# A change to a kernel

A Trainium2 kernel in raw Bass. Each change is traced through the code before it is run; then its result is given, and at the end why.

## The inputs

From the reference program:

~~~python
D_MODEL = 1024
BATCH = 1
SEQ = 256
DEPTH = 1
N_META = 16
BLOCK = 128
PAD_FRONT = BLOCK - N_META
N_HEADS = 8
QK_NOPE = 64
QK_ROPE = 32
V_DIM = 64
Q_LORA = 256
KV_LORA = 128
ROPE_THETA = 10000.0
ATTN_SCALE = (QK_NOPE + QK_ROPE) ** -0.5
ATTN_WIDTH = N_HEADS * V_DIM
CONV_DIM = 512
CONV_GROUPS = 8
CONV_W = 3
MIX_WIDTH = ATTN_WIDTH + CONV_DIM
IN_COLS = Q_LORA + KV_LORA + QK_ROPE + 3 * CONV_DIM
SPLITS = [Q_LORA, Q_LORA + KV_LORA, Q_LORA + KV_LORA + QK_ROPE,
          Q_LORA + KV_LORA + QK_ROPE + CONV_DIM, Q_LORA + KV_LORA + QK_ROPE + 2 * CONV_DIM]
N_GROUPS = 4
EXPERTS_PER_GROUP = 8
N_EXPERTS = N_GROUPS * EXPERTS_PER_GROUP
TOP_K = 2
D_FF = 256
EPS = 1e-6
NEG_INF = -1e30
CHUNK = 64
Q_BLOCK = 128
DA_HEADS = 4
DA_HEAD_DIM = 64
DA_V_DIM = 2 * DA_HEAD_DIM
DA_WIDTH = DA_HEADS * DA_V_DIM
ALIBI_MAX = 8.0
RET_HEADS = 4
RET_QK_DIM = 64
RET_V_DIM = 128
RET_WIDTH = RET_HEADS * RET_V_DIM
MIX_WIDTH_2 = DA_WIDTH + RET_WIDTH
DA_V_COLS = DA_WIDTH
def setup_inputs(seed=0):
    out = dict(first_inputs(seed))
    for name, value in second_inputs(seed + 1).items():
        if name != "x":
            out[name + "_2"] = value
    return out
def setup_inputs(seed=0):
    import zlib
    import numpy as np
    out = dict(_drawn_inputs(seed))
    spreads = {}
    factors = {'b_group_router': 3.972,
     'attn_norm_g_2': 2.908,
     'da_lambda_q2_2': 7.501,
     'da_lambda_k2_2': 5.629,
     'da_subln_g_2': 7.81,
     'ffn_norm_g_2': 3.974,
     'router_group_b_2': 8.0,
     'router_expert_b_2': 8.0,
     'final_norm_g_2': 8.045,
     'da_lambda_q1_2': 8.0}
    for name, (base, spread) in spreads.items():
        noise = np.random.default_rng([zlib.crc32(name.encode()), seed]).standard_normal(out[name].shape)
        drawn = base * np.exp(spread * noise) if base else spread * noise
        out[name] = __import__('jax').numpy.asarray(drawn.astype(out[name].dtype))
    for name, factor in factors.items():
        out[name] = (out[name] * factor).astype(out[name].dtype)
    return out
~~~

## The kernel

This version passes the check below. Parts that the changes do not touch are left out, as marked.

~~~python
from contextlib import ExitStack
import numpy as np
import concourse.bass as bass
from concourse import mybir
ALU = mybir.AluOpType
ACT = mybir.ActivationFunctionType
F32 = mybir.dt.float32
I32 = mybir.dt.int32
F32R = mybir.dt.float32r
AX = mybir.AxisListType.X
P = 128
D = 1024
KC = D // P
TOK = 256
TT = TOK // P
META = 16
COLS = META + TOK
EPS = 1e-6
NEG = -1e30
HEADS, NOPE, ROPE, VD = 8, 64, 32, 64
QK = NOPE + ROPE
QL, KVL = 256, 128
# ... lines 23 to 26 left out
DH = 4
DD = 64
DV = 128
LAMBDA_INIT = 0.2
LN_GAMMA = [float(np.log1p(-np.exp2(-5.0 - h))) for h in range(DH)]
# ... lines 32 to 37 stand in the diff
CH = 2048
def stream_of_phase_one(t):
# ... lines 40 to 82 left out
def two_block_kernel(nc, t, out):
    ctx = ExitStack()
    with ctx:
        def sb(name, shape, dt=F32):
            return ctx.enter_context(nc.sbuf_tensor(name, shape, dt))
# ... lines 88 to 107 left out
        def ev(name):
            name = SHARED[name][0] if name in SHARED else name
            if name not in events:
                events[name] = ctx.enter_context(nc.semaphore(name))
            return events[name]
# ... lines 113 to 119 left out
        xT = sb("xT", [P, KC, COLS])
        gain_row = sb("gain_row", [P, D])
        ident = sb("ident", [P, P])
        ones = sb("ones", [P, P])
        before = sb("before", [P, P])
        gk = sb("gk", [P, 4, KC])
        gq = sb("gq", [P, 2])
        gkv = sb("gkv", [P, 1])
        rows = sb("rows", [21, P])
        cols = sb("cols", [P, 21])
# ... lines 130 to 135 stand in the diff
        rounds_i = sb("rounds_i", [P, 2], I32)
        small = sb("small", [P, 640])
        ps = ctx.enter_context(nc.psum_tensor("ps", [P, 8, 512], F32))
# ... lines 139 to 153 left out
        tiny = carve(small)
# ... lines 155 to 186 left out
        r_c = tiny(1)
        slot_weight = tiny(1)
        ahead = tiny(3)
# ... lines 190 to 192 left out
        r_gm = tiny(2, 4)
        r_pen = tiny(2, 4)
# ... lines 195 to 205 stand in the diff
        kr = a(3, ROPE, start=1152)
        cqT = a(2, TOK)
# ... lines 208 to 213 left out
        pr = a(2, 4, COLS)
# ... lines 215 to 222 left out
        rtmp = a(HEADS, ROPE)
        mask = a(COLS)
# ... lines 225 to 232 stand in the diff
        y = m(D)
        wonehot = m(TT, P)
        comb = m(TT, EXPERTS)
        posm = m(TT, EXPERTS)
        routed = m(TT, EXPERTS)
        mask1 = m(TT, EXPERTS)
# ... lines 239 to 266 stand in the diff
        on_da = qdT.rearrange("p h t -> p (h t)").rearrange("p (t n) -> p t n", t=TT)
        on_r = kdT.rearrange("p h t -> p (h t)").rearrange("p (t n) -> p t n", t=TT)
# ... lines 269 to 273 left out
        chunk_used = ev("chunk_used")
        phase_one = stream_of_phase_one(t)
        phase_two = stream_of_phase_two(t)
        moes = [
            dict(tag="m1", gate=t["w_gate"], up=t["w_up"], down=t["w_down"], ff=256, gains=1),
            dict(tag="m2", gate=t["expert_w_gate_2"], up=t["expert_w_up_2"], down=t["expert_w_down_2"], ff=512,
                 gains=3),
        ]
        TURN = {"m1": 1, "m2": 2}
        EARLIER = {"m1": 0, "m2": PAIRS}
        n = len(phase_one)
        for cfg, after in zip(moes, (phase_two, [])):
# ... lines 286 to 300 left out
        def extra_rounds(eng, tag):
# ... lines 302 to 304 left out
            first = eng.value_load(rounds_i[0:1, 0:1], min_val=0, max_val=MAX_ROUNDS - 1)
# ... lines 306 to 308 left out
        def _(sp):
            def load(n0, spec, turn, per_turn):
                src, shape = spec
# ... lines 312 to 320 left out
            for cfg, rest in zip(moes, (phase_two, [])):
# ... lines 322 to 335 left out
                extra, earlier_x = extra_rounds(sp, tag)
# ... lines 337 to 357 left out
        def _(pool):
            def keep_where(v, op, fill, base, pattern, mult):
                return pool.affine_select(out=v, in_=v, compare_op=op, fill=fill, base=base, pattern=pattern,
                                          channel_multiplier=mult)
            pool.memset(ident[:, :], 0.0).then_inc(ev("g0"), 1)
            pool.memset(ones[:, :], 1.0).then_inc(ev("tables_ready"), 1)
# ... lines 364 to 366 left out
            keep_where(ident[:, :], ALU.not_equal, 1.0, 0, [[-1, P]], 1).then_inc(ev("tables_ready"), 1)
            keep_where(before[:, :], ALU.is_ge, 0.0, -1, [[1, P]], -1).then_inc(ev("tables_ready"), 1)
# ... lines 369 to 374 stand in the diff
            for j, name in enumerate(("pre_ffn_norm", "attn_norm_g_2", "ffn_norm_g_2")):
                pool.dma_start(gk[:, j + 1, :], t[name][0].rearrange("(p c) -> p c", c=KC))\
# ... lines 377 to 386 left out
            for j, name in enumerate(("da_lambda_q1_2", "da_lambda_q2_2", "da_lambda_k1_2", "da_lambda_k2_2")):
                pool.dma_start(lams[:, j, :], t[name].broadcast_to([P, DD])).then_inc(ev("lams_in"), 16)
            def squares_sum(src, dst, waits, tag, done):
                n = 0 if tag == "conv" else 2 * CC - 2
                for c in range(CC):
# ... lines 392 to 396 left out
                    if c:
                        add = pool.tensor_tensor(dst, dst, sq[:, 2, :], ALU.add)
# ... lines 399 to 407 left out
            def split_tokens(tag):
                for tt in range(TT):
                    pool.wait_ge(ev("xs_ready"), {"m1": 4, "m2": 8}[tag] + tt)
                    pool.tensor_copy(xs_high[:, tt, :].bitcast(F32R), xs[:, tt, :]).then_inc(ev("xs_high"), 1)
                    pool.wait_ge(ev("xs_high"), 2 * TURN[tag] - 1 + tt)
                    pool.tensor_tensor(xs_low[:, tt, :].bitcast(F32R), xs[:, tt, :], xs_high[:, tt, :], ALU.subtract)\
                        .then_inc(ev("xs_low"), 1)
            pool.wait_ge(*nth("mixed1", TT))
            pool.iota(dist_i, pattern=[[-1, TOK]], base=P, channel_multiplier=1).then_inc(ev("dist_i_ready"), 1)
            split_tokens("m1")
            pool.wait_ge(ev("dist_ready"), 1)
            pool.iota(dist_i, pattern=[[1, TOK]], base=0, channel_multiplier=-1).then_inc(ev("lag_i_ready"), 1)
            pool.wait_ge(ev("decay_raw"), DH)
            keep_where(decay, ALU.is_ge, 0.0, 0, [[0, DH], [1, TOK]], -1).then_inc(ev("decay_ready"), 1)
            split_tokens("m2")
        def products_done(cfg, n, j, sfx=""):
            if sfx:
                return ev(f"{cfg['tag']}_x_used"), n * cfg["per"] + j
            return chunk_used, n * cfg["per"] + (cfg["base"] + j)
# ... lines 427 to 433 stand in the diff
                act.activation(hT[:, 0:ff // P, :], ps[:, 6, 0:ff].rearrange("p (c s) -> p c s", s=P), ACT.Copy)\
# ... lines 435 to 454 stand in the diff
        def moe_vector(dve, cfg, chain):
            tag, ff, per = cfg["tag"], cfg["ff"], cfg["per"]
            ups = KC * ff // CH * 4
            def expert_cols(v, pair):
                return v[:, :, bass.ds(2 * pair, 2)].unsqueeze(3).broadcast_to([P, TT, 2, CAP])
            def slots():
# ... lines 461 to 473 stand in the diff
                dve.tensor_tensor(four(wonehot), expert_cols(posm, pair), slots(), ALU.is_equal)\
                    .then_inc(ev(f"wraw{sfx}"), 1)
# ... lines 476 to 488 stand in the diff
                dve.tensor_tensor(hs[:, 0:ff], sil[:, 0:ff], ps[:, 5, 0:ff], ALU.mult).then_inc(ev(f"h{sfx}"), 1)
            def take_scatter(n, sfx=""):
                dve.wait_ge(ev(f"scatp{sfx}"), n + 1)
                dve.tensor_reduce(slot_weight, ps[:, 7, 0:256], AX, ALU.max).then_inc(ev(f"scat{sfx}"), 1)
                dve.tensor_scalar(scat.bitcast(F32R), ps[:, 7, 0:256].rearrange("p (t s) -> p t s", s=P), 0.0, None,
                                  ALU.is_gt)\
                    .then_inc(ev(f"scat{sfx}"), 1)
            def take_y(n, sfx=""):
                dve.wait_ge(ev(f"y0p{sfx}"), n + 1)
                dve.wait_ge(ev(f"scat{sfx}"), n * 2 + 2)
                dve.tensor_scalar(y[:, 0:512], ps[:, 6, :], slot_weight, None, ALU.mult).then_inc(ev(f"y0{sfx}"), 1)
                for half in range(2):
                    v, high, low = (u_[:, 512 * half:512 * half + 512] for u_ in (y, y_high, y_low))
                    dve.wait_ge(ev(f"y{half}{sfx}"), n + 1)
# ... lines 503 to 576 stand in the diff
                        j += 2
                return j
            def turn_hidden(n, sfx=""):
                pe.wait_ge(ev(f"h{sfx}"), n + 1)
                for c in range(fc):
                    tr = pe.transpose(ps[:, 6, c * P:(c + 1) * P], hs[:, c:ff:fc], ident[:, :])
                tr.then_inc(ev(f"hTp{sfx}"), 1)
            def turn_weights(n, sfx=""):
                pe.wait_ge(ev(f"wonehot{sfx}"), n + 1)
                for tt in range(TT):
                    tr = pe.transpose(ps[:, 7, tt * P:(tt + 1) * P], wonehot[:, tt, :], ident[:, :])
                tr.then_inc(ev(f"scatp{sfx}"), 1)
            def down(get, used, j, n, sfx=""):
                pe.wait_ge(ev(f"hT{sfx}"), n + 1)
                for c0 in range(0, fc, 2):
                    chunks = get(j, (2, D))
                    for half in range(2):
                        if half == 1 and c0 == 0:
                            pe.wait_ge(ev(f"scat{sfx}"), n * 2 + 2)
                        for k in range(2):
                            for e in range(2):
                                mm = pe.matmul(ps[CAP * e:CAP * e + CAP, 6 + half, :],
                                               hT[:, c0 + k, CAP * e:CAP * e + CAP],
                                               chunks[e][:, k, 512 * half:512 * half + 512],
                                               start=(c0 + k == 0), stop=(c0 + k == fc - 1), skip_group_check=True)
                                if half == 1 and k == 1:
                                    mm.then_inc(used, 1)
                        if half == 0 and c0 + 2 == fc:
                            mm.then_inc(ev(f"y0p{sfx}"), 1)
                    j += 2
            def scatter(n, half, first, last, sfx=""):
                pe.wait_ge(ev(f"y_parts{sfx}"), n * 4 + (2 * half + 2))
                for part, v in enumerate((y_high, y_low)):
                    for tt in range(TT):
                        mm = pe.matmul(ps[:, 2 * tt + half, :], scat[:, tt, :].bitcast(F32R),
# ... lines 612 to 618 stand in the diff
                        views = []
                        for e in range(2):
                            slot, lap = (n0 + j + e) % RING, (n0 + j + e) // RING
                            pe.wait_ge(landed[slot], turn * (16 * (2 * per // RING)) + 16 * (lap + 1))
# ... lines 623 to 657 stand in the diff
            pe.wait_ge(ev("rounds"), TURN[tag])
# ... lines 659 to 684 stand in the diff
            def over(v, n):
                return v.unsqueeze(2).broadcast_to([P, TT, n])
            def first_of(values, top, hit, ids, lowest, mask_out, n):
                chain(dve.tensor_tensor(hit, values, over(top, n), ALU.is_ge))
                chain(dve.scalar_tensor_tensor(hit, hit, -64.0, ids, ALU.mult, ALU.add))
                chain(dve.tensor_reduce(lowest, hit, AX, ALU.min))
# ... lines 691 to 696 stand in the diff
            dve.tensor_tensor(r_gd, A, over(r_gmax, GROUPS), ALU.subtract).then_inc(ev("router_diff"), 1)
# ... lines 698 to 707 left out
            chain(dve.scalar_tensor_tensor(em, mask1, -2e30, em, ALU.mult, ALU.add))
            chain(dve.tensor_reduce(r_m2, em, AX, ALU.max))
# ... lines 710 to 715 stand in the diff
            dve.wait_ge(ev("router_exp"), 2 * TURN[tag])
# ... lines 717 to 722 left out
            chain(dve.tensor_tensor(comb, comb, e_t, ALU.add))
# ... lines 724 to 734 stand in the diff
            chain(dve.tensor_reduce(rnd[:, 3:4], rnd[:, 0:3], AX, ALU.add))
            dve.tensor_copy(rounds_i[:, TURN[tag] - 1:TURN[tag]], rnd[:, 3:4]).then_inc(ev("rounds"), 1)
        def route_scalar(act, tag):
            act.wait_ge(ev("router_pe"), 3 * TURN[tag] - 2)
            act.activation(lgT[0:36, :], ps[0:36, 6, 0:TOK], ACT.Identity, bias=br[:, :]).then_inc(ev("lgT"), 1)
            act.wait_ge(ev("router_diff"), 2 * TURN[tag] - 1)
            act.activation(r_ge, r_gd, ACT.Exp).then_inc(ev("router_exp"), 1)
            act.wait_ge(ev("router_diff"), 2 * TURN[tag])
            act.activation(r_e, r_dd, ACT.Exp).then_inc(ev("router_exp"), 1)
        def logits(pe, tag, tt):
            pe.wait_ge(ev("wr"), 32 * TURN[tag])
# ... lines 746 to 771 left out
        def mean_square(act, tag, tt, src, junk, wait, parts=P):
# ... lines 773 to 778 left out
        def one_over(dve, tag, tt, chain, parts=P):
# ... lines 780 to 814 left out
        def take_last_turned(act, tag, g):
            act.wait_ge(ev("turned"), STAGES_TURNED[tag] + 4)
            for k in range(4, KC):
                act.activation(xT[:, k, META + P:COLS], ps[:, TURN_BANKS[tag][3], (k - 4) * P:(k - 3) * P], ACT.Copy,
                               scale=gk[:, g, k:k + 1]).then_inc(ev("xT_scalar"), 1)
# ... lines 820 to 830 left out
        def _(act):
# ... lines 832 to 901 left out
            act.activation(fine_root, ps[:, 1, 0:4], ACT.Sqrt, bias=eps).then_inc(ev("fine_root"), 1)
            act.wait_ge(ev("fine_r"), 1)
            act.wait_ge(*nth("pcp", 2))
            for tt in range(TT):
                for half in range(2):
                    act.activation(mix[:, tt, 512 * half:512 * half + 512], ps[:, 2 + 2 * tt + half, :],
                                   ACT.Copy, scale=fine_r[:, 0, tt:tt + 1]).then_inc(ev("mixc"), 1)
# ... lines 909 to 912 left out
            act.dma_start(gain_row[:, :], t["post_ffn_norm"].broadcast_to([P, D])).then_inc(ev("gain_row"), 16)
# ... lines 914 to 929 stand in the diff
            for tt in range(TT):
# ... lines 931 to 938 left out
            for c in range(DH):
                act.wait_ge(*nth("kdp", c + 1))
                act.activation(kdT[:, c, :], ps[:, 4 + c, 0:TOK], ACT.Copy).then_inc(ev("kd_ready"), 1)
# ... lines 942 to 962 left out
            for tt in range(TT):
                for kind, bank in ((0, 1 + 2 * tt), (1, 2 + 2 * tt)):
# ... lines 965 to 971 left out
                    act.activation(hroot[:, tt, 4 * kind:4 * kind + 4], hss[:, tt, 4 * kind:4 * kind + 4], ACT.Sqrt,
                                   bias=eps).then_inc(ev("hroot"), 1)
# ... lines 974 to 993 left out
        def _(dve):
            count = [0]
            def chain(ins):
                count[0] += 1
                ins.then_inc(ev("vector_chain"), 1)
                dve.wait_ge(ev("vector_chain"), count[0])
# ... lines 1000 to 1010 left out
            take_first_turned(dve, 0)
# ... lines 1012 to 1020 stand in the diff
            chain(dve.tensor_scalar(turns_, ang, float(1 / (2 * np.pi)), None, ALU.mult))
            chain(dve.tensor_scalar(turns_, turns_, ROUNDER, None, ALU.add))
            chain(dve.tensor_scalar(turns_, turns_, ROUNDER, None, ALU.subtract))
            for part in (TWO_PI_HI, TWO_PI_MID, TWO_PI_LO):
                chain(dve.scalar_tensor_tensor(ang, turns_, -part, ang, ALU.mult, ALU.add))
# ... lines 1026 to 1033 stand in the diff
            chain(dve.tensor_copy(cs[:, :, half:ROPE], cs[:, :, 0:half]))
            dve.wait_ge(ev("zroot"), 1)
# ... lines 1036 to 1052 left out
            for tile in range(3):
                parts, bank, at = (P, tile, QL + KVL) if tile < TT else (META, 2, KVL)
# ... lines 1055 to 1075 left out
            for kb in range(3):
                parts = P if kb < 2 else META
                dve.wait_ge(*nth("vp", kb + 1))
                dve.tensor_copy(vtok[0:parts, kb, :], ps[0:parts, [6, 7, 0][kb], :]).then_inc(ev("v_ready"), 1)
            for c in range(CC):
# ... lines 1081 to 1083 left out
                dve.wait_ge(ev("u_ready"), c + 1)
                chain(dve.tensor_scalar(conv[:, c, :], u[:, c, META - 2:COLS - 2], cols[:, c:c + 1], None, ALU.mult))
# ... lines 1086 to 1092 stand in the diff
                if g >= 2:
                    dve.wait_ge(ev("pTp"), g - 1)
# ... lines 1095 to 1126 left out
            for tt in range(TT):
                dve.wait_ge(*nth("pap", tt + 1))
                part = mix[:, tt, :].rearrange("p (a b) -> p a b", a=2)
                dve.scalar_tensor_tensor(part, ps[:, (6, 0)[tt]:(8, 2)[tt], :], fine_r[:, 1, tt:tt + 1], part,
                                         ALU.mult, ALU.add).then_inc(ev("mixa"), 1)
# ... lines 1132 to 1136 left out
                dve.tensor_tensor(h[:, tt, :], h[:, tt, :], mix[:, tt, :], ALU.add).then_inc(ev("mixed1"), 1)
                one_over(dve, "n1", tt, chain)
# ... lines 1139 to 1150 stand in the diff
            chain(dve.tensor_copy(decay[:, 0, P:TOK], dist[:, P:TOK]))
            chain(dve.scalar_tensor_tensor(dist[:, P:TOK], decay[:, 0, P:TOK], -1.0, decay[:, 0, P:TOK], ALU.mult, ALU.max))
# ... lines 1153 to 1157 left out
            dve.tensor_copy(dist, dist_i).then_inc(ev("lag_ready"), 1)
            dve.wait_ge(ev("lams_in"), 64)
            chain(dve.tensor_tensor(lams[:, 0:2, :], lams[:, 0:2, :], lams[:, 2:4, :], ALU.mult))
# ... lines 1161 to 1166 stand in the diff
                one_over(dve, "o2", tt, chain)
                chain(dve.scalar_tensor_tensor(xs[:, tt, :].rearrange("p (a b) -> p a b", a=2), ps[:, 2 * tt:2 * tt + 2, :],
                                               rstd[:, tt:tt + 1], gain_row[:, :].rearrange("p (a b) -> p a b", a=2),
                                               ALU.mult, ALU.mult))
                dve.tensor_tensor(h[:, tt, :], h[:, tt, :], xs[:, tt, :], ALU.add).then_inc(ev("h_two"), 1)
# ... lines 1172 to 1176 left out
            for c in range(DH):
                dve.wait_ge(*nth("qdp", c + 1))
                dve.tensor_copy(qdT[:, c, :], ps[:, c, 0:TOK]).then_inc(ev("qd_ready"), 1)
# ... lines 1180 to 1210 left out
            for tt in range(TT):
                for kind, bank in ((0, 1 + 2 * tt), (1, 2 + 2 * tt)):
# ... lines 1213 to 1218 left out
                    last = dve.tensor_tensor(hd, ps[:, bank, :].rearrange("p (h e) -> p h e", h=DH),
                                             r_.unsqueeze(2).broadcast_to([P, DH, DV]), ALU.mult)
                    if kind:
                        chain(last)
                        dve.wait_ge(*nth("gr_ready", tt + 1))
                        last = dve.tensor_tensor(dst, dst, gr[:, tt, :], ALU.mult)
# ... lines 1225 to 1237 left out
            for tt in range(TT):
                hv = h[:, tt, :].rearrange("p (a b) -> p a b", a=2)
                dve.tensor_tensor(hv, ps[:, 2 * tt:2 * tt + 2, :], hv, ALU.add).then_inc(ev("h_four"), 1)
# ... lines 1241 to 1245 left out
        @block.tensor
        def _(pe):
# ... lines 1248 to 1254 stand in the diff
                for tile in range(3):
                    parts, lo, c0 = (P, META + tile * P, 0) if tile < TT else (META, 0, QL)
# ... lines 1257 to 1261 left out
                mm.then_inc(chunk_used, 1)
# ... lines 1263 to 1306 left out
            for kb in range(3):
                parts = P if kb < 2 else META
# ... lines 1309 to 1341 left out
            def weigh_values(g):
# ... lines 1343 to 1360 left out
                for hh in range(4):
                    head = h0 + hh
                    half = NOPE * (head % 2)
# ... lines 1364 to 1536 left out
_OUTS = [((1, 256, 1024), 'float32')]
# ... lines 1538 to 1548 left out
    shape, dtype = _OUTS[0]
# ... lines 1550 to 1553 left out
~~~

## The check

Each version is built for the chip and then run in the instruction-level simulator with its race detector on. The run must end, and the outputs must be finite and agree with the reference within bounds. A version can fail by a data race, a semaphore race, a deadlock, NaN or inf, wrong values, a read of memory that it has not written, or a refusal by the build. The simulator fills memory that was never written with NaN and refuses most reads of bytes that still belong to an earlier tile.

## Change 1, to the kernel above

~~~diff
--- before.py
+++ after.py
@@ -32,6 +32,7 @@
 SLOPES = [float(np.exp2(-8.0 * (h + 1) / DH)) for h in range(DH)]
 GROUPS, PER_GROUP, EXPERTS = 4, 8, 32
 CAP = 64
+SLOTS = 2 * TOK
 PAIRS = EXPERTS // 2
 MAX_ROUNDS = TOK // CAP
 RING = 12
@@ -130,6 +131,9 @@
         lams = sb("lams", [P, 4, DD])
         iota_i = sb("iota_i", [P, CAP], I32)
         iota = sb("iota", [P, CAP])
+        from_one = sb("from_one", [P, SLOTS])
+        first_slot = sb("first_slot", [P, EXPERTS + 1])
+        starts_i = sb("starts_i", [P, EXPERTS], I32)
         slot_no = sb("slot_no", [P, CAP])
         wr = sb("wr", [P, KC, 36])
         br = sb("br", [36, 1])
@@ -195,11 +199,13 @@
         hss = tiny(2, 8)
         hroot = tiny(2, 8)
         hrs = tiny(2, 8)
+        top8 = tiny(TT, 8)
         pos_i = sb("pos_i", [P, 4], I32)
         with nc.sbuf_tensor("work", [P, 17664], F32) as work:
             pass
-        sb("under_parts", [P, 10240])
-        parts = sb("parts", [P, 2 * D + TT * P + 2 * TT * D + TT * 2 * P])
+        UNDER = 12288
+        sb("under_parts", [P, UNDER])
+        parts = sb("parts", [P, 2 * TT * D + TT * SLOTS])
         a = carve(work)
         zq = a(3, 384)
         sq = a(3, TOK, start=0)
@@ -225,8 +231,10 @@
         pT = qs.rearrange("p t h d -> p (t h d)").rearrange("p (k h c) -> p k h c", k=3, h=4)
         meta = attnT.rearrange("p c t -> p (c t)")[0:META, :]
         metan = conv.rearrange("p c t -> p (c t)")[0:META, :]
+        from_one_i = pr.rearrange("p a b c -> p (a b c)")[:, 0:SLOTS].bitcast(I32)
         m = carve(work)
-        xgT = m(KC, 2 * P)
+        xgP = m(KC, SLOTS + CAP)
+        xg2 = m(2, KC, P)
         sil = m(512)
         hs = m(512)
         hT = m(4, P)
@@ -239,28 +247,29 @@
         mask2 = m(TT, EXPERTS)
         em = m(TT, EXPERTS)
         e_t = m(TT, EXPERTS)
-        lg = m(TT, 36)
-        assert 2048 + 512 * 3 + 1024 + 256 + 7 * 64 + 72 <= 5632
-        lgT = m(TOK, start=17664 - TOK)
+        slot_of = m(TT, EXPERTS)
+        bias = m(DH, TOK)
+        decay = m(DH, TOK)
+        dist = m(TOK)
+        assert 4608 + 2048 + 1536 + 1024 + 256 + 8 * 64 + 2048 + 256 <= UNDER
+        lg = m(TT, 36, start=KC * (SLOTS + CAP))
+        lgT = m(TOK)
+        dist_i = y[:, 0:TOK].bitcast(I32)
         exact = carve(parts)
-        y_high = exact(D)
+        xs_high = exact(TT, D)
+        xs_low = exact(TT, D)
+        onehot = exact(TT, SLOTS)
+        y_high = exact(D, start=0)
         y_low = exact(D)
         scat = exact(TT, P)
-        xs_high = exact(TT, D)
-        xs_low = exact(TT, D)
-        onehot = exact(TT, 2 * P)
-        assert 10240 + parts.shape[1] <= 17664 - TOK
+        assert UNDER + parts.shape[1] <= 17664
+        spare = (xT[:, :, :].rearrange("p c t -> p (c t)")[:, 0:CH], work[:, 14592:14592 + CH])
         b = carve(work)
-        bias = b(DH, TOK, start=5632)
-        decay = b(DH, TOK)
-        dist = b(TOK)
-        dist_i = work[:, 5632 + 2048 + 256:5632 + 2048 + 512].bitcast(I32)
-        spare = (xT[:, :, :].rearrange("p c t -> p (c t)")[:, 0:CH], work[:, 8192:8192 + CH])
-        qdT = b(DH, TOK, start=8192)
+        qdT = b(DH, TOK, start=5120)
         kdT = b(DH, TOK)
         rT = b(4, TOK)
         vda = b(TT, 512)
-        vr = b(TT, 512)
+        vr = b(TT, 512, start=UNDER)
         gr = b(TT, 512)
         sd1 = b(8, TOK)
         sd0 = b(8, P)
@@ -369,6 +378,7 @@
             keep_where(mask, ALU.is_ge, NEG, META + P, [[-1, COLS]], 1).then_inc(ev("tables_ready"), 1)
             pool.iota(iota_i[:, :], pattern=[[1, CAP]], base=0, channel_multiplier=0).then_inc(ev("tables_ready"), 1)
             pool.iota(pos_i[:, 3:4], pattern=[[1, 1]], base=0, channel_multiplier=1).then_inc(ev("tables_ready"), 1)
+            pool.iota(from_one_i, pattern=[[1, SLOTS]], base=1, channel_multiplier=0).then_inc(ev("tables_ready"), 1)
             for j in range(ROPE // 2):
                 f = np.float32(1.0) / np.float32(10000.0) ** np.float32(2.0 * j / ROPE)
                 pool.memset(freq[:, j:j + 1], float(f)).then_inc(ev("tables_ready"), 1)
@@ -427,7 +437,20 @@
         def moe_scalar(act, cfg):
             tag, ff, per = cfg["tag"], cfg["ff"], cfg["per"]
             gates = KC * ff // CH * 2
-            def pair(n, m, sfx=""):
+            turn = TURN[tag] - 1
+            def take_gathered(f):
+                act.wait_ge(ev("gathered"), KC * turn + f + 1)
+                act.activation(xgP[:, f, 0:SLOTS], ps[:, 4 + f % 4, :], ACT.Copy, scale=gk[:, cfg["gains"], f:f + 1])\
+                    .then_inc(ev("xgP_odd"), 1)
+            def window(e):
+                return bass.ds(act.value_load(starts_i[0:1, bass.ds(e, 1)], min_val=0, max_val=SLOTS), CAP)
+            def bring(pair, buf, done):
+                for e in range(2):
+                    act.activation(xg2[:, buf, :, CAP * e:CAP * e + CAP], xgP[:, :, window(2 * pair + e)], ACT.Copy)\
+                        .then_inc(done, 1)
+            def pair(n, m, sfx="", bring_next=None):
+                if bring_next is not None:
+                    bring(*bring_next, ev("xg"))
                 act.wait_ge(*products_done(cfg, m, gates, sfx))
                 act.activation(sil[:, 0:ff], ps[:, 4, 0:ff], ACT.Silu).then_inc(ev(f"sil{sfx}"), 1)
                 act.wait_ge(ev(f"hTp{sfx}"), n + 1)
@@ -435,20 +458,34 @@
                     .then_inc(ev(f"hT{sfx}"), 1)
                 act.wait_ge(*products_done(cfg, m, per, sfx))
                 act.activation(y[:, 512:1024], ps[:, 7, :], ACT.Copy, scale=slot_weight).then_inc(ev(f"y1{sfx}"), 1)
+            take_gathered(1)
+            take_gathered(3)
+            act.wait_ge(ev("placed"), 5 * TURN[tag])
+            second = window(1)
+            for half in range(2):
+                act.wait_ge(ev("xgP_even"), 4 * turn + 2 * half + 2)
+                act.wait_ge(ev("xgP_odd"), 4 * turn + 2 * half + 2)
+                act.activation(xg2[:, 0, 4 * half:4 * half + 4, CAP:2 * CAP], xgP[:, 4 * half:4 * half + 4, second],
+                               ACT.Copy).then_inc(ev("xg"), 1)
+                if half == 0:
+                    take_gathered(5)
+                    take_gathered(7)
+            first = EARLIER[tag]
             for p0, turns in LOOPS:
-                first = EARLIER[tag] + p0
                 if turns == 1:
                     for k in range(2):
-                        pair(first + k, p0 + k)
+                        pair(first + p0 + k, p0 + k, "", (p0 + k + 1, (k + 1) % 2) if p0 + k + 1 < PAIRS else None)
                 else:
                     with act.Fori(0, turns) as i:
                         for k in range(2):
-                            pair(i * 2 + (first + k), i * 2 + (p0 + k))
+                            pair(i * 2 + (first + p0 + k), i * 2 + (p0 + k), "", (i * 2 + (p0 + k + 1), (k + 1) % 2))
             act.wait_ge(ev("rounds"), TURN[tag])
             extra, earlier_x = extra_rounds(act, tag)
             with act.If(extra > 0):
                 with act.Fori(0, extra) as r:
+                    act.wait_ge(ev(f"{tag}_slots"), r * 3 + 3)
                     with act.Fori(0, PAIRS) as q:
+                        bring(q, 0, ev("xg_x"))
                         pair(earlier_x * 2 + (r * PAIRS + q), r * PAIRS + q, "_x")
             act.activation(ahead[:, TURN[tag] - 1:TURN[tag]], eps, ACT.Sqrt)
             act.wait_ge(ev("experts_summed"), earlier_x * 2 + extra * PAIRS + TURN[tag])
@@ -461,13 +498,6 @@
                 return slot_no[:, :].unsqueeze(1).unsqueeze(1).broadcast_to([P, TT, 2, CAP])
             def four(v):
                 return v.rearrange("p t (e s) -> p t e s", e=2)
-            def build_onehot(q, g, sfx=""):
-                if not isinstance(g, int) or g > 0:
-                    dve.wait_ge(ev(f"xgp{sfx}"), g * 4)
-                dve.tensor_tensor(onehot.bitcast(F32R).rearrange("p t (e s) -> p t e s", e=4),
-                                  posm[:, :, bass.ds(4 * q, 4)].unsqueeze(3).broadcast_to([P, TT, 4, CAP]),
-                                  slot_no[:, :].unsqueeze(1).unsqueeze(1).broadcast_to([P, TT, 4, CAP]), ALU.is_equal)\
-                    .then_inc(ev(f"onehot{sfx}"), 1)
             def build_weighted(pair, n, sfx=""):
                 if not isinstance(n, int) or n > 0:
                     dve.wait_ge(ev(f"scatp{sfx}"), n)
@@ -476,13 +506,10 @@
                 dve.wait_ge(ev(f"wraw{sfx}"), n + 1)
                 dve.tensor_tensor(four(wonehot), four(wonehot), expert_cols(comb, pair), ALU.mult)\
                     .then_inc(ev(f"wonehot{sfx}"), 1)
-            def take_gathered(g, sfx=""):
-                for b in range(4):
-                    dve.wait_ge(ev(f"xgp{sfx}"), g * 4 + (b + 1))
-                    gain = gk[:, cfg["gains"], 2 * b:2 * b + 2].unsqueeze(2).broadcast_to([P, 2, 2 * P])
-                    dve.tensor_tensor(xgT[:, 2 * b:2 * b + 2, :],
-                                      ps[:, 6 + b % 2, :].rearrange("p (c s) -> p c s", s=2 * P),
-                                      gain, ALU.mult).then_inc(ev(f"xg{sfx}"), 1)
+            def take_gathered(f):
+                dve.wait_ge(ev("gathered"), KC * (TURN[tag] - 1) + f + 1)
+                dve.tensor_scalar(xgP[:, f, 0:SLOTS], ps[:, 4 + f % 4, :], gk[:, cfg["gains"], f:f + 1], None, ALU.mult)\
+                    .then_inc(ev("xgP_even"), 1)
             def hidden(n, m, sfx=""):
                 dve.wait_ge(ev(f"sil{sfx}"), n + 1)
                 dve.wait_ge(*products_done(cfg, m, ups, sfx))
@@ -503,74 +530,71 @@
                     dve.tensor_copy(high.bitcast(F32R), v).then_inc(ev(f"y_parts{sfx}"), 1)
                     dve.wait_ge(ev(f"y_parts{sfx}"), n * 4 + (2 * half + 1))
                     dve.tensor_tensor(low.bitcast(F32R), v, high, ALU.subtract).then_inc(ev(f"y_parts{sfx}"), 1)
-            def two_pairs(q, last):
-                for odd in range(2):
-                    p = q * 2 + odd
-                    n = q * 2 + (EARLIER[tag] + odd)
-                    build_weighted(p, n)
-                    if odd and not last:
-                        build_onehot(q + 1, q + (EARLIER[tag] // 2 + 1))
-                    hidden(n, p)
-                    if odd and not last:
-                        take_gathered(q + (EARLIER[tag] // 2 + 1))
-                    take_scatter(n)
-                    take_y(n)
-            build_onehot(0, EARLIER[tag] // 2)
+            def one_pair(p, n):
+                build_weighted(p, n)
+                hidden(n, p)
+                take_scatter(n)
+                take_y(n)
+            for f in range(0, KC, 2):
+                take_gathered(f)
+            if tag == "m2":
+                weigh_experts(dve, tag, chain)
             count_rounds(dve, tag, chain)
-            take_gathered(EARLIER[tag] // 2)
-            two_pairs(0, False)
-            with dve.Fori(0, PAIRS // 2 - 2) as i:
-                two_pairs(i + 1, False)
-            two_pairs(PAIRS // 2 - 1, True)
+            one_pair(0, EARLIER[tag])
+            with dve.Fori(1, PAIRS) as p:
+                one_pair(p, p + EARLIER[tag])
             dve.wait_ge(ev("rounds"), TURN[tag])
             extra, earlier_x = extra_rounds(dve, tag)
             with dve.If(extra > 0):
                 with dve.Fori(0, extra) as r:
-                    dve.wait_ge(ev("experts_summed"), TURN[tag])
+                    dve.wait_ge(ev("experts_summed"), r * PAIRS + (earlier_x * 2 + TURN[tag]))
                     dve.tensor_scalar(slot_no[:, :], slot_no[:, :], float(CAP), None, ALU.add)\
                         .then_inc(ev(f"{tag}_slots"), 1)
-                    with dve.Fori(0, PAIRS // 2) as q:
-                        dve.wait_ge(ev(f"{tag}_slots"), r + 1)
-                        g = earlier_x + (r * (PAIRS // 2) + q)
-                        build_onehot(q, g, "_x")
-                        take_gathered(g, "_x")
-                        for odd in range(2):
-                            n = g * 2 + odd
-                            build_weighted(q * 2 + odd, n, "_x")
-                            hidden(n, r * PAIRS + (q * 2 + odd), "_x")
-                            take_scatter(n, "_x")
-                            take_y(n, "_x")
+                    dve.tensor_scalar(first_slot[:, :], first_slot[:, :], float(CAP), float(SLOTS), ALU.add, ALU.min)\
+                        .then_inc(ev(f"{tag}_slots"), 1)
+                    dve.wait_ge(ev(f"{tag}_slots"), r * 3 + 2)
+                    dve.tensor_copy(starts_i[:, :], first_slot[:, 0:EXPERTS]).then_inc(ev(f"{tag}_slots"), 1)
+                    with dve.Fori(0, PAIRS) as q:
+                        n = earlier_x * 2 + (r * PAIRS + q)
+                        build_weighted(q, n, "_x")
+                        hidden(n, r * PAIRS + q, "_x")
+                        take_scatter(n, "_x")
+                        take_y(n, "_x")
             dve.wait_ge(ev("experts_summed"), earlier_x * 2 + extra * PAIRS + TURN[tag])
         def moe_tensor(pe, cfg):
             tag, ff, per = cfg["tag"], cfg["ff"], cfg["per"]
             fc = ff // P
             rows_ = CH // ff
-            def gather(g, part, sfx="", free=None):
-                if part == 0:
-                    pe.wait_ge(ev(f"onehot{sfx}"), g + 1)
-                for b in range(2):
-                    if free is not None:
-                        pe.wait_ge(ev(f"y{b}"), free + 1)
-                    if part == 1:
-                        pe.wait_ge(ev(f"xg{sfx}"), g * 4 + (b + 1))
-                    for c in range(2):
-                        feature = 4 * part + 2 * b + c
-                        for k, v in enumerate((xs_high, xs_low)):
-                            for tt in range(TT):
-                                mm = pe.matmul(ps[:, 6 + b, c * 2 * P:(c + 1) * 2 * P],
-                                               v[:, tt, feature::KC].bitcast(F32R), onehot[:, tt, :].bitcast(F32R),
-                                               start=(k + tt == 0), stop=(k + tt == 2))
-                    mm.then_inc(ev(f"xgp{sfx}"), 1)
-            def gates_and_ups(get, used, g, odd, sfx=""):
-                pe.wait_ge(ev(f"xg{sfx}"), g * 4 + 4)
+            turn_ = TURN[tag] - 1
+            def gather():
+                for f in range(KC):
+                    if f == 0:
+                        pe.wait_ge(ev("onehot"), TT * TURN[tag])
+                    if f == 3:
+                        pe.wait_ge(ev("placed"), 5 * TURN[tag])
+                    if f >= 4:
+                        pe.wait_ge(ev("xgP_odd" if f % 2 else "xgP_even"), 4 * turn_ + (f - 4) // 2 + 1)
+                    for k, v in enumerate((xs_high, xs_low)):
+                        for tt in range(TT):
+                            mm = pe.matmul(ps[:, 4 + f % 4, :], v[:, tt, f::KC].bitcast(F32R),
+                                           onehot[:, tt, :].bitcast(F32R), start=(k + tt == 0), stop=(k + tt == 2))
+                    mm.then_inc(ev("gathered"), 1)
+            def gates_and_ups(get, used, n, odd, first=False, sfx=""):
+                if not first:
+                    pe.wait_ge(ev(f"xg{sfx}"), n * 2 + 2)
                 j = 0
                 for which in range(2):
                     for k0 in range(0, KC, rows_):
                         chunks = get(j, (rows_, ff))
+                        if first and which == 0 and k0 % 4 == 0:
+                            pe.wait_ge(ev("xg"), n * 2 + (2 if k0 + rows_ > 4 else 1))
+                            pe.wait_ge(ev("xgP_even"), 4 * turn_ + 3)
                         for k in range(rows_):
                             for e in range(2):
-                                mm = pe.matmul(ps[CAP * e:CAP * e + CAP, 4 + which, 0:ff],
-                                               xgT[:, k0 + k, P * odd + CAP * e:P * odd + CAP * e + CAP], chunks[e][:, k, :],
+                                slots = xg2[:, odd, k0 + k, CAP * e:CAP * e + CAP]
+                                if first and e == 0:
+                                    slots = xgP[:, k0 + k, 0:CAP]
+                                mm = pe.matmul(ps[CAP * e:CAP * e + CAP, 4 + which, 0:ff], slots, chunks[e][:, k, :],
                                                start=(k0 + k == 0), stop=(k0 + k == KC - 1), skip_group_check=True)
                                 if k == rows_ - 1:
                                     mm.then_inc(used, 1)
@@ -612,7 +636,7 @@
                                        v[:, 512 * half:512 * half + 512].bitcast(F32R),
                                        start=first and part == 0, stop=last and part == 1, skip_group_check=True)
                 return mm
-            def two_pairs(q, q_first, turn, first, last):
+            def two_pairs(q, q_first, turn, first):
                 def getter(odd):
                     n0 = cfg["base"] + (2 * q_first + odd) * per
                     def get(j, shape):
@@ -623,35 +647,26 @@
                             views.append(chunk_view(slot, shape))
                         return views
                     return get
-                g = q + EARLIER[tag] // 2
                 for odd in range(2):
                     n = q * 2 + (EARLIER[tag] + odd)
-                    first_pair, ahead = first and not odd, odd and not last
+                    first_pair = first and not odd
                     if not first_pair:
                         done = q * 2 + (EARLIER[tag] + odd - 1)
                     opens = tag == "m2" and first and odd
-                    j = gates_and_ups(getter(odd), chunk_used, g, odd)
-                    if ahead:
-                        gather(g + 1, 0, free=q * 2 + EARLIER[tag])
+                    j = gates_and_ups(getter(odd), chunk_used, n, odd, first_pair)
                     if not first_pair:
                         scatter(done, 0, opens, False)
-                    if ahead:
-                        gather(g + 1, 1)
-                        pe.wait_ge(ev("xg"), g * 4 + 7)
                     turn_hidden(n)
                     if not first_pair:
                         scatter(done, 1, opens, False)
-                    if ahead:
-                        pe.wait_ge(ev("xg"), g * 4 + 8)
                     turn_weights(n)
                     down(getter(odd), chunk_used, j, n)
             pe.wait_ge(ev("xs_low"), TT * TURN[tag])
-            for part in range(2):
-                gather(EARLIER[tag] // 2, part)
-            two_pairs(0, 0, 0, True, False)
+            gather()
+            two_pairs(0, 0, 0, True)
             with pe.Fori(0, PAIRS // 2 - 2) as i:
-                two_pairs(i + 1, 1, i, False, False)
-            two_pairs(PAIRS // 2 - 1, PAIRS // 2 - 1, 0, False, True)
+                two_pairs(i + 1, 1, i, False)
+            two_pairs(PAIRS // 2 - 1, PAIRS // 2 - 1, 0, False)
             for half in range(2):
                 mm = scatter(EARLIER[tag] + PAIRS - 1, half, False, True)
             mm.then_inc(ev("experts_summed"), 1)
@@ -659,26 +674,22 @@
             extra, earlier_x = extra_rounds(pe, tag)
             with pe.If(extra > 0):
                 with pe.Fori(0, extra) as r:
-                    with pe.Fori(0, PAIRS // 2) as q:
-                        g = earlier_x + (r * (PAIRS // 2) + q)
+                    with pe.Fori(0, PAIRS) as q:
+                        n = earlier_x * 2 + (r * PAIRS + q)
                         used = ev(f"{tag}_x_used")
-                        for part in range(2):
-                            gather(g, part, "_x")
-                        for odd in range(2):
-                            n = g * 2 + odd
-                            def get(j, shape):
-                                turn = r * PAIRS + (q * 2 + odd)
-                                for e in range(2):
-                                    pe.wait_ge(ev(f"{tag}_x_landed{e}"), (turn * (per // 2) + (j // 2 + 1)) * 16)
-                                return [spare[e][:, 0:shape[0] * shape[1]].rearrange("p (a b) -> p a b", b=shape[1])
-                                        for e in range(2)]
-                            j = gates_and_ups(get, used, g, odd, "_x")
-                            turn_hidden(n, "_x")
-                            turn_weights(n, "_x")
-                            down(get, used, j, n, "_x")
-                            for half in range(2):
-                                mm = scatter(n, half, False, True, "_x")
-                            mm.then_inc(ev("experts_summed"), 1)
+                        def get(j, shape):
+                            turn = r * PAIRS + q
+                            for e in range(2):
+                                pe.wait_ge(ev(f"{tag}_x_landed{e}"), (turn * (per // 2) + (j // 2 + 1)) * 16)
+                            return [spare[e][:, 0:shape[0] * shape[1]].rearrange("p (a b) -> p a b", b=shape[1])
+                                    for e in range(2)]
+                        j = gates_and_ups(get, used, n, 0, sfx="_x")
+                        turn_hidden(n, "_x")
+                        turn_weights(n, "_x")
+                        down(get, used, j, n, "_x")
+                        for half in range(2):
+                            mm = scatter(n, half, False, True, "_x")
+                        mm.then_inc(ev("experts_summed"), 1)
         def route(dve, tag, chain):
             A = lg[:, :, 0:GROUPS]
             E = lg[:, :, GROUPS:36]
@@ -691,6 +702,7 @@
                 chain(dve.tensor_tensor(mask_out, hit, over(lowest, n), ALU.is_equal))
             ids4 = iota[:, 0:GROUPS].unsqueeze(1).broadcast_to([P, TT, GROUPS])
             ids32 = iota[:, 0:EXPERTS].unsqueeze(1).broadcast_to([P, TT, EXPERTS])
+            chain(dve.memset(first_slot[:, 0:1], 0.0))
             dve.wait_ge(ev("router_pe"), 3 * TURN[tag] - 1)
             chain(dve.tensor_copy(lg, ps[:, 7, 0:72].rearrange("p (t e) -> p t e", t=TT)))
             chain(dve.tensor_reduce(r_gmax, A, AX, ALU.max))
@@ -710,6 +722,9 @@
             dve.tensor_tensor(r_dd, r_m2, r_m1, ALU.subtract).then_inc(ev("router_diff"), 1)
             first_of(em, r_m2, e_t, ids32, r_i2, mask2, EXPERTS)
             dve.tensor_tensor(routed, mask1, mask2, ALU.add).then_inc(ev("routed"), 1)
+        def weigh_experts(dve, tag, chain):
+            def over(v, n):
+                return v.unsqueeze(2).broadcast_to([P, TT, n])
             dve.wait_ge(ev("router_exp"), 2 * TURN[tag] - 1)
             chain(dve.tensor_reduce(r_gsum, r_ge, AX, ALU.add))
             chain(dve.reciprocal(r_gw, r_gsum))
@@ -724,11 +739,25 @@
         def place(dve, tag, chain):
             dve.wait_ge(ev("router_pe"), 3 * TURN[tag])
             pos = ps[:, 7, 128:192].rearrange("p (t e) -> p t e", t=TT)
+            chain(dve.tensor_tensor_scan(first_slot[:, 1:EXPERTS + 1], ones[:, 0:EXPERTS], ps[:, 7, 192:224], 0.0,
+                                         ALU.mult, ALU.add))
+            first = first_slot[:, 0:EXPERTS].unsqueeze(1).broadcast_to([P, TT, EXPERTS])
+            chain(dve.scalar_tensor_tensor(slot_of, pos, 1.0, first, ALU.add, ALU.add))
+            chain(dve.tensor_tensor(slot_of, slot_of, routed, ALU.mult))
+            for tt in range(TT):
+                chain(dve.max(top8[:, tt, :], slot_of[:, tt, :]))
+            for tt in range(TT):
+                chain(dve.tensor_scalar(onehot[:, tt, :].bitcast(F32R), from_one[:, :], top8[:, tt, 0:1], None,
+                                        ALU.is_equal))
+                dve.scalar_tensor_tensor(onehot[:, tt, :].bitcast(F32R), from_one[:, :], top8[:, tt, 1:2],
+                                         onehot[:, tt, :], ALU.is_equal, ALU.add).then_inc(ev("onehot"), 1)
             chain(dve.scalar_tensor_tensor(posm, pos, 1.0, routed, ALU.add, ALU.mult))
+            dve.tensor_reduce(r_c, ps[:, 7, 192:224], AX, ALU.max).then_inc(ev("placed"), 1)
+            dve.tensor_copy(starts_i[:, :], first_slot[:, 0:EXPERTS]).then_inc(ev("placed"), 1)
+            dve.memset(xgP[:, :, SLOTS:SLOTS + CAP], 0.0).then_inc(ev("placed"), 1)
             dve.tensor_scalar(posm, posm, -1.0, None, ALU.add).then_inc(ev("placed"), 1)
             dve.tensor_copy(slot_no[:, :], iota[:, :]).then_inc(ev("placed"), 1)
-            dve.tensor_reduce(r_c, ps[:, 7, 192:224], AX, ALU.max).then_inc(ev("placed"), 1)
-            dve.wait_ge(ev("placed"), 3 * TURN[tag])
+            dve.wait_ge(ev("placed"), 5 * TURN[tag])
         def count_rounds(dve, tag, chain):
             for k in range(1, MAX_ROUNDS):
                 chain(dve.tensor_scalar(rnd[:, k - 1:k], r_c, float(CAP * k), None, ALU.is_gt))
@@ -914,16 +943,16 @@
             take_last_turned(act, "n1", 1)
             act.wait_ge(ev("br"), 32)
             route_scalar(act, "m1")
-            for tt in range(TT):
-                act.wait_ge(chunk_used, 16)
-                act.activation(sil[:, 256 * tt:256 * tt + 256], ps[:, 4 + tt, 0:256], ACT.Silu).then_inc(ev("sh_sil"), 1)
-            act.wait_ge(ev("sh_hTp"), 1)
-            act.activation(hT, ps[:, 6, :].rearrange("p (c s) -> p c s", s=P), ACT.Copy).then_inc(ev("sh_hT"), 1)
             act.wait_ge(ev("lag_ready"), 1)
             for hh in range(DH):
                 act.activation(decay[:, hh, :], dist, ACT.Exp, scale=LN_GAMMA[hh]).then_inc(ev("decay_raw"), 1)
             act.wait_ge(ev("lam_a"), 1)
             act.activation(lam_b, lam_a, ACT.Exp).then_inc(ev("lam_b"), 1)
+            for tt in range(TT):
+                act.wait_ge(chunk_used, 16)
+                act.activation(sil[:, 256 * tt:256 * tt + 256], ps[:, 4 + tt, 0:256], ACT.Silu).then_inc(ev("sh_sil"), 1)
+            act.wait_ge(ev("sh_hTp"), 1)
+            act.activation(hT, ps[:, 6, :].rearrange("p (c s) -> p c s", s=P), ACT.Copy).then_inc(ev("sh_hT"), 1)
             act.wait_ge(ev("router_pe"), 1)
             load_router(act, "router_group_w_2", "router_group_b_2", "router_expert_w_2", "router_expert_b_2")
             moe_scalar(act, moes[0])
@@ -1012,9 +1041,9 @@
             dve.wait_ge(ev("pos_in"), 32)
             chain(dve.tensor_copy(posf[:, 0:2], pos_i[:, 0:2]))
             chain(dve.tensor_scalar(posf[:, 0:2], posf[:, 0:2], float(META), None, ALU.add))
-            dve.wait_ge(ev("tables_ready"), 6 + ROPE // 2)
+            dve.wait_ge(ev("tables_ready"), 7 + ROPE // 2)
             chain(dve.tensor_copy(posf[:, 2:3], pos_i[:, 3:4]))
-            dve.wait_ge(ev("tables_ready"), 6 + ROPE // 2)
+            dve.wait_ge(ev("tables_ready"), 7 + ROPE // 2)
             half = ROPE // 2
             chain(dve.tensor_tensor(ang, posf.unsqueeze(2).broadcast_to([P, 3, half]),
                                     freq.unsqueeze(1).broadcast_to([P, 3, half]), ALU.mult))
@@ -1026,8 +1055,9 @@
             chain(dve.tensor_scalar(ang, ang, 3.1415925, -3.1415925, ALU.min, ALU.max))
             chain(dve.tensor_scalar(turns_, ang, -1.0, None, ALU.mult))
             dve.tensor_tensor(turns_, turns_, ang, ALU.max).then_inc(ev("ang_ready"), 2)
-            dve.wait_ge(ev("tables_ready"), 6 + ROPE // 2)
+            dve.wait_ge(ev("tables_ready"), 7 + ROPE // 2)
             chain(dve.tensor_copy(iota[:, :], iota_i[:, :]))
+            chain(dve.tensor_copy(from_one[:, :], from_one_i))
             dve.wait_ge(*nth("sin_ready", 1))
             chain(dve.tensor_scalar(sn[:, :, 0:half], sn[:, :, half:ROPE], -1.0, None, ALU.mult))
             dve.wait_ge(*nth("cos_ready", 1))
@@ -1086,7 +1116,7 @@
                 for w in (1, 2):
                     chain(dve.scalar_tensor_tensor(conv[:, c, :], u[:, c, META - 2 + w:COLS - 2 + w],
                                                    cols[:, 4 * w + c:4 * w + c + 1], conv[:, c, :], ALU.mult, ALU.add))
-            dve.wait_ge(ev("tables_ready"), 6 + ROPE // 2)
+            dve.wait_ge(ev("tables_ready"), 7 + ROPE // 2)
             def mask_and_max(g):
                 b_, keys = g % 2, SC_KEYS[g // 2]
                 dve.wait_ge(ev("scp"), g + 1)
@@ -1139,12 +1169,7 @@
                 dve.tensor_scalar(xs[:, tt, :], h[:, tt, :], rstd[:, tt:tt + 1], None, ALU.mult).then_inc(ev("xs_ready"), 1)
             take_turned(dve, "n1", 1, 1)
             route(dve, "m1", chain)
-            for tt in range(TT):
-                dve.wait_ge(ev("sh_sil"), tt + 1)
-                dve.wait_ge(chunk_used, 16)
-                dve.tensor_tensor(hs[:, 256 * tt:256 * tt + 256], sil[:, 256 * tt:256 * tt + 256],
-                                  ps[:, 4 + tt, 256:512], ALU.mult).then_inc(ev("sh_h"), 1)
-            place(dve, "m1", chain)
+            weigh_experts(dve, "m1", chain)
             dve.wait_ge(*nth("dist_i_ready", 1))
             chain(dve.tensor_copy(dist, dist_i))
             chain(dve.tensor_scalar(decay[:, 0, 0:P], dist[:, 0:P], 1.0, None, ALU.mult))
@@ -1161,6 +1186,12 @@
             dve.tensor_reduce(lam_a, lams[:, 0:2, :], AX, ALU.add).then_inc(ev("lam_a"), 1)
             dve.wait_ge(ev("lam_b"), 1)
             chain(dve.scalar_tensor_tensor(lam, lam_b[:, 0:1], LAMBDA_INIT, lam_b[:, 1:2], ALU.add, ALU.subtract))
+            for tt in range(TT):
+                dve.wait_ge(ev("sh_sil"), tt + 1)
+                dve.wait_ge(chunk_used, 16)
+                dve.tensor_tensor(hs[:, 256 * tt:256 * tt + 256], sil[:, 256 * tt:256 * tt + 256],
+                                  ps[:, 4 + tt, 256:512], ALU.mult).then_inc(ev("sh_h"), 1)
+            place(dve, "m1", chain)
             moe_vector(dve, moes[0], chain)
             dve.wait_ge(ev("gain_row"), 32)
             for tt in range(TT):
@@ -1248,7 +1279,7 @@
             def chunk(n, spec):
                 pe.wait_ge(landed[n % RING], 16 * (n // RING + 1))
                 return chunk_view(n % RING, spec[1])
-            pe.wait_ge(ev("tables_ready"), 6 + ROPE // 2)
+            pe.wait_ge(ev("tables_ready"), 7 + ROPE // 2)
             turn_first_tokens(pe)
             for j in range(2):
                 w = chunk(j, phase_one[j])
~~~

### Trace

1. Hunks in order.
- Constants: `SLOTS = 512`.
- New SBUF: `from_one`, `first_slot`, `starts_i`, `top8`. `UNDER = 12288`, `parts` resized.
- `from_one_i` lies over `pr`. `xgT` becomes `xgP` (8 x 576) and `xg2` (2 x 8 x 128). `bias`, `decay`, `dist`, `dist_i`, `lg`, `lgT`, `y_high`, `y_low`, `scat`, `spare`, `qdT`..`vda` move.
- Pool: one more iota on `tables_ready`; waits become 23.
- ACT: odd features evacuated from banks 5 and 7, windows copied by `value_load`, new event `xgP_odd`, and `xg`, `xg_x` now raised here.
- DVE: even features, pair loop, `weigh_experts` split out, `place` extended (`placed` 3 to 5, `onehot` 2 per turn), `{tag}_slots` 3 per extra round.
- PE: one gather through banks 4 to 7, simpler `two_pairs`, pairwise extra loop.
- ACT and DVE: the lag, decay and lambda work moves ahead of the shared expert.

2. Layout. xgP 0..4608, xg2 ..6656, sil/hs/hT ..8192, y ..9216, wonehot ..9472, eight tables of 64 ..9984, bias ..11008, decay ..12032, dist ..12288. That equals `UNDER` exactly. Parts holds 4096 + 1024 = 5120 words, ending at 17408, within 17664. `lg` is 4608..4680 and `lgT` ..4936, inside xg2. The full SBUF total cannot be formed because the ring and token buffers are left out.

3. Does `y_high` (parts 0..1024) destroy `xs_high` too early? DVE writes it after `y0p`, which PE raises after the whole gather. `scat` at 2048..2304 lies over `xs_low`, and is written after `scatp`, also later on PE. In extra rounds nothing gathers again, since `xgP` keeps all 512 slots. The alias holds.

4. `spare[1]` is work 14592..16640, that is parts 2304..4352: `xs_low` and the start of `onehot`. The extra load lines are left out, but `extra_rounds(sp, tag)` follows the ordinary ring loads, which reuse 12 slots over 16 pairs and so presuppose consumption by late pairs. The gather precedes those on PE. The boundary meets `scat` exactly without overlap.

5. Phase two: qdT 5120..6144, kdT, rT, vda ..9216, vr 12288..13312, gr ..14336, sd1 from 14336. Bias, decay and dist (9984..12288) are untouched by these and by every m buffer during m1. m2's `lgT` ends at 4936, below qdT. Pool's m2 split waits `xs_ready`, which follows the phase-two result.

6. `tables_ready`: ones, ident, before, mask, iota, pos are 6, the new iota 7, plus 16 frequencies = 23. Printed waits are all changed. `from_one` is copied by DVE before its own `mask_and_max` work, so later `pr` use follows it. Whether something early lies over `pr` sits in left-out lines.

7. `place`. The scan computes state*1 + count, so `first_slot[1:33]` is the inclusive sum, and with the zero in column 0 columns 0..31 are exclusive starts. It takes one PSUM and one SBUF input; `slot_of` likewise. The VectorE limit is one PSUM tensor input, as the Trainium skill's PSUM page states, so both are legal. Slot numbers run 1..512; a token's two are its two largest values, found by the eight-way max. `from_one` compares against 1..512. Each dependent read is behind `chain`.

8. `placed`: r_c, starts, memset, posm, slot_no make 5, matching `5 * TURN[tag]`. Does the gather overwrite bank 7 while `place` reads counts there? f = 3 waits `placed` 5, or 10 in m2. Banks 4 and 5 at f = 0 and 1 were read by the shared expert; `onehot` comes after the DVE product, which waited `sh_sil`. Closed.

9. Bank reuse: f = 4 waits even 1 (f = 0 evacuated), f = 5 odd 1, f = 6 even 2, f = 7 odd 2. DVE takes 0, 2, 4, 6; ACT takes 1, 3, waits `placed`, then even 2 and odd 2, then 5 and 7. PE at f = 5 needs only ACT's take of 1. No cycle.

10. First pair. m1 has `rows_` 8, so PE waits `xg` 2 and `xgP_even` 3 before reading features 0..7. Is feature 6 evacuated? The second `xg` increment followed ACT's wait for even 4 and odd 4, so it carries that order. m2 has `rows_` 4: k0 = 0 waits `xg` 33 and even 7, which frees bank 4; k0 = 4 waits `xg` 34. Bank 5 is opened after that, with f = 5 evacuated. Expert 0 reads `xgP[..., 0:64]`, start 0. Banks 6 and 7 are safe for `turn_hidden` and `turn_weights` by the same wait.

11. `xg` totals: 2 initially, then 2 for each of pairs 1..15 = 32. Pair n waits 2n + 2: n = 1 gives 4, n = 8 gives 18, n = 15 gives 32, and m2 starts at 33. `LOOPS` is left out; its turns-of-one branch stops the bring at PAIRS. Could pair p + 1 overwrite a buffer pair p - 1 still reads? ACT has already waited `products_done(cfg, m, per)` for p - 1, after its gates and ups. Closed.

12. Windows: start at most 512, so columns reach 576; 512..576 are zeroed before `placed` 5, which ACT waits on. Rows beyond an expert's own count belong to its neighbours, but `wonehot` has no entry there, so `scat` and the weight are zero. All columns are written and finite.

13. `value_load` with `bass.ds(e, 1)` inside a loop on ACT: the passing code uses `value_load` with a fixed index and dynamic slices separately. Register supply and the dynamic-index load rest on the builder, so no fault can be fixed from these lines.

14. Extra rounds: three slot increments per round; ACT waits 3r + 3, DVE waits 3r + 2 before copying starts. DVE waits `experts_summed` at 16r + TURN plus the earlier pairs, so the previous round's windows are consumed. `first_slot` advances by 64, capped at 512. One `experts_summed` increment per pair matches the final wait.

15. Pair loop on PE, DVE and ACT: bank 6 is rewritten by `turn_hidden` after `scatter(done, 0)`, which waited `y_parts`; bank 7 after `scatter(done, 1)`, whose parts needed `y1`. Bank 4 is rewritten after `h` of the preceding pair. The removed `xg` waits guarded gather use of banks 6 and 7, which no longer exists.

16. Reordering: DVE now waits `lam_b` before the shared product. ACT supplies it after `lag_ready` and `lam_a`, both from DVE, and before waiting for the shared products. Pool's second iota needs `dist_ready` and the m1 split, both fed by DVE earlier. `router_exp` comes before all of it. No cycle. `dist_i` over `y[:, 0:256]` is read by DVE before its first `y` write. Whether an early junk write of `mean_square` lies at that address is left out.

17. `weigh_experts` in m2 runs after `xg2` may have overwritten `lg`. Its printed lines use `r_ge`, `mask1`-derived tables and `comb`, not `lg`; some lines are left out.

18. The riskiest new access is the first pair's direct read of `xgP` with mixed DVE and ACT evacuation, closed by ACT's wait on even and odd 4 before the second `xg`. No printed line shows a fault. The remaining risk is in left-out overlays and the dynamic `value_load`. The forecast is a pass.

Verdict before the run: it passes the check (chance of passing: 70 in 100).

### Result

The version passed the check.

## Why change 1 passed

A near version failed with a data race:

~~~text
PsumBankConflict: PSUM bank conflict (core 0): PE WRITE(ps) and the earlier DVE READ(ps) both use PSUM bank 4, partitions 0-31, and nothing orders them: the earlier instruction is DVE instruction #463 and engine PE is only synchronized with DVE instructions through #462.
[cut]
~~~

From that version to this one:

~~~diff
--- before.py
+++ after.py
@@ -589,4 +589,5 @@
                         if first and which == 0 and k0 % 4 == 0:
                             pe.wait_ge(ev("xg"), n * 2 + (2 if k0 + rows_ > 4 else 1))
+                            pe.wait_ge(ev("xgP_even"), 4 * turn_ + 3)
                         for k in range(rows_):
                             for e in range(2):
~~~

The weak place is the first pair's gate matmuls, which write `ps[..., 4 + which, 0:ff]`. With `which` 0 that is bank 4, where the gather put features 0 and 4.

In m2, `rows_` is 2048 // 512 = 4, so at `k0` 0 PE waits only for the first `xg`. ACT raises that after `xgP_even` and `xgP_odd` each reach 4*1 + 2 = 6, which covers DVE's reads of features 0 and 2, not 4. PE's own gather waits reach no further. The line `pe.wait_ge(ev("xgP_even"), 4 * turn_ + 3)` waits for 7, the read of feature 4.

The near version lacks that line. Its message gives a PE write and an unordered DVE read in bank 4, with PE synchronized only through #462. #463 is likely m2's `take_gathered(4)`; the message does not name the line. In m1, `rows_` is 8, PE waits for the second `xg`, and ACT has by then waited for `xgP_even` 4, so the line adds nothing there.

The deciding rule is the message's and the Trainium skill's PSUM page: two engines on one bank and quadrant need an order, and on trn2 a collision is a hardware error. No chip run is shown: not run.

The trace in hindsight. The forecast was right. Step 10 decided it: it recounted `xg` 33 and even 7 for m2 and said that this "frees bank 4", which is the line the near version lacks.

Step 18 is false for m2: "closed by ACT's wait on even and odd 4 before the second `xg`". There PE reads features 0 to 3 after the first `xg`, which follows counts of 6; the second `xg` guards only features 4 to 7.

The pass settles, for the simulator, the doubt of step 13 over `value_load` with a dynamic index and the doubts over left-out lines in steps 6, 16 and 17. The doubt of step 4 concerns the extra rounds, and no output shows that one ran. Steps 4, 6, 16 and 17, and step 11 on `LOOPS`, rested on unprinted lines.

To carry over. When matmuls start on a partly evacuated gather, check per bank that the last read by each evacuating engine is ordered before the new write, separately for each chunk size, since a readiness count for the data may not cover a later feature in the reused bank.
